# Start-up of layer 0: the split of x, the first weight tiles and the sum of squares redistributed over ScalarE, VectorE, GpSimd and TensorE

A Trainium2 kernel in raw Bass, reviewed for correctness before it was run.

## The reference

~~~python
import math
import jax, jax.numpy as jnp
from jax import lax
import numpy as np
D_MODEL = 1024
BATCH = 1
SEQ = 512
DEPTH = 2
D_MIX = D_MODEL
D_CONV = D_MIX // 2
CONV_WIDTH = 31
CONV_PAD = CONV_WIDTH // 2
HEAD_DIM = 64
N_Q_HEADS = (D_MIX - D_CONV) // HEAD_DIM
N_KV_HEADS = 2
GQA_GROUP = N_Q_HEADS // N_KV_HEADS
D_ATTN = N_Q_HEADS * HEAD_DIM
D_KV = N_KV_HEADS * HEAD_DIM
D_IN = 2 * D_CONV + D_ATTN + 2 * D_KV
WINDOW = 128
BLOCK = 128
D_FF = 2816
EPS = 1e-6
kernel_name = "hybrid_conformer_conv_swa_alibi_macaron"
def alibi_slopes(n_heads):
    return np.asarray([2.0 ** (-8.0 * (h + 1) / n_heads) for h in range(n_heads)], dtype=np.float32)
def rmsnorm(x, g):
    xf = x.astype(jnp.float32)
    y = xf * lax.rsqrt(jnp.mean(xf * xf, axis=-1, keepdims=True) + EPS)
    return (y * g.astype(jnp.float32)).astype(x.dtype)
def layernorm(x, g, b):
    xf = x.astype(jnp.float32)
    mu = jnp.mean(xf, axis=-1, keepdims=True)
    var = jnp.mean(jnp.square(xf - mu), axis=-1, keepdims=True)
    y = (xf - mu) * lax.rsqrt(var + EPS)
    return (y * g.astype(jnp.float32) + b.astype(jnp.float32)).astype(x.dtype)
def swiglu(x, w_gate, w_up, w_down):
    return (jax.nn.silu(x @ w_gate) * (x @ w_up)) @ w_down
def conformer_conv(u, conv_w, conv_b, ln_g, ln_b):
    a, gate = jnp.split(u, 2, axis=-1)
    h = a * jax.nn.sigmoid(gate)
    h = lax.conv_general_dilated(
        h, conv_w[:, None, :].astype(h.dtype),
        window_strides=(1,), padding=[(CONV_PAD, CONV_PAD)],
        dimension_numbers=("NWC", "WIO", "NWC"),
        feature_group_count=D_CONV) + conv_b
    h = layernorm(h, ln_g, ln_b)
    return jax.nn.silu(h)
def windowed_gqa_sink(q, k, v, sink):
    B, S, _ = q.shape
    nb = S // BLOCK
    q = q.reshape(B, nb, BLOCK, N_KV_HEADS, GQA_GROUP, HEAD_DIM)
    pad = ((0, 0), (WINDOW, WINDOW), (0, 0))
    kp = jnp.pad(k, pad).reshape(B, nb + 2, BLOCK, N_KV_HEADS, HEAD_DIM)
    vp = jnp.pad(v, pad).reshape(B, nb + 2, BLOCK, N_KV_HEADS, HEAD_DIM)
    kb = jnp.concatenate([kp[:, 0:nb], kp[:, 1:nb + 1], kp[:, 2:nb + 2]], axis=2)
    vb = jnp.concatenate([vp[:, 0:nb], vp[:, 1:nb + 1], vp[:, 2:nb + 2]], axis=2)
    scale = 1.0 / math.sqrt(HEAD_DIM)
    scores = jnp.einsum("bnqkgd,bnskd->bnkgqs", q, kb).astype(jnp.float32) * scale
    dist = (jnp.arange(BLOCK)[:, None] + BLOCK) - jnp.arange(3 * BLOCK)[None, :]
    key_pos = jnp.arange(nb)[:, None] * BLOCK - BLOCK + jnp.arange(3 * BLOCK)[None, :]
    valid = (jnp.abs(dist) <= WINDOW)[None] & ((key_pos >= 0) & (key_pos < S))[:, None, :]
    slopes = jnp.asarray(alibi_slopes(N_Q_HEADS)).reshape(N_KV_HEADS, GQA_GROUP)
    bias = -slopes[:, :, None, None] * jnp.abs(dist).astype(jnp.float32)
    scores = jnp.where(valid[None, :, None, None], scores + bias[None, None], -jnp.inf)
    sink_b = sink.astype(jnp.float32).reshape(N_KV_HEADS, GQA_GROUP)[None, None, :, :, None, None]
    m = jnp.maximum(jnp.max(scores, axis=-1, keepdims=True), sink_b)
    p = jnp.exp(scores - m)
    denom = jnp.sum(p, axis=-1, keepdims=True) + jnp.exp(sink_b - m)
    o = jnp.einsum("bnkgqs,bnskd->bnqkgd", (p / denom).astype(v.dtype), vb)
    return o.reshape(B, S, D_ATTN)
def setup_inputs(seed: int = 0) -> dict:
    key = jax.random.key(seed)
    ks = jax.random.split(key, 24)
    f32 = jnp.float32
    def nrm(k, shape, scale):
        return jax.random.normal(k, shape, f32) * scale
    def gain(k, shape):
        return 1.0 + 0.02 * jax.random.normal(k, shape, f32)
    return {
        "x": jax.random.normal(ks[0], (BATCH, SEQ, D_MODEL), f32),
        "ffn1_norm": gain(ks[1], (DEPTH, D_MODEL)),
        "ffn1_w_gate": nrm(ks[2], (DEPTH, D_MODEL, D_FF), D_MODEL ** -0.5),
        "ffn1_w_up": nrm(ks[3], (DEPTH, D_MODEL, D_FF), D_MODEL ** -0.5),
        "ffn1_w_down": nrm(ks[4], (DEPTH, D_FF, D_MODEL), D_FF ** -0.5),
        "mix_norm": gain(ks[5], (DEPTH, D_MODEL)),
        "w_in": nrm(ks[6], (DEPTH, D_MODEL, D_IN), D_MODEL ** -0.5),
        "conv_w": nrm(ks[7], (DEPTH, CONV_WIDTH, D_CONV), CONV_WIDTH ** -0.5),
        "conv_b": nrm(ks[8], (DEPTH, D_CONV), 0.01),
        "conv_ln_g": gain(ks[9], (DEPTH, D_CONV)),
        "conv_ln_b": nrm(ks[10], (DEPTH, D_CONV), 0.01),
        "attn_sink": nrm(ks[11], (DEPTH, N_Q_HEADS), 0.5),
        "out_norm_conv": gain(ks[12], (DEPTH, D_CONV)),
        "out_norm_attn": gain(ks[13], (DEPTH, D_ATTN)),
        "w_out": nrm(ks[14], (DEPTH, D_MIX, D_MODEL), D_MIX ** -0.5),
        "ffn2_norm": gain(ks[15], (DEPTH, D_MODEL)),
        "ffn2_w_gate": nrm(ks[16], (DEPTH, D_MODEL, D_FF), D_MODEL ** -0.5),
        "ffn2_w_up": nrm(ks[17], (DEPTH, D_MODEL, D_FF), D_MODEL ** -0.5),
        "ffn2_w_down": nrm(ks[18], (DEPTH, D_FF, D_MODEL), D_FF ** -0.5),
        "final_norm": gain(ks[19], (D_MODEL,)),
    }
def reference(x, ffn1_norm, ffn1_w_gate, ffn1_w_up, ffn1_w_down, mix_norm, w_in,
              conv_w, conv_b, conv_ln_g, conv_ln_b, attn_sink, out_norm_conv,
              out_norm_attn, w_out, ffn2_norm, ffn2_w_gate, ffn2_w_up, ffn2_w_down,
              final_norm):
    c0 = 2 * D_CONV
    c1 = c0 + D_ATTN
    c2 = c1 + D_KV
    for l in range(DEPTH):
        x = x + 0.5 * swiglu(rmsnorm(x, ffn1_norm[l]), ffn1_w_gate[l], ffn1_w_up[l], ffn1_w_down[l])
        h = rmsnorm(x, mix_norm[l])
        u = h @ w_in[l]
        y_conv = conformer_conv(u[..., :c0], conv_w[l], conv_b[l], conv_ln_g[l], conv_ln_b[l])
        y_attn = windowed_gqa_sink(u[..., c0:c1], u[..., c1:c2], u[..., c2:], attn_sink[l])
        y = jnp.concatenate([rmsnorm(y_conv, out_norm_conv[l]),
                             rmsnorm(y_attn, out_norm_attn[l])], axis=-1)
        x = x + y @ w_out[l]
        x = x + 0.5 * swiglu(rmsnorm(x, ffn2_norm[l]), ffn2_w_gate[l], ffn2_w_up[l], ffn2_w_down[l])
    return rmsnorm(x, final_norm)
_drawn_inputs = setup_inputs
def setup_inputs(seed=0):
    import zlib
    import numpy as np
    out = dict(_drawn_inputs(seed))
    spreads = {}
    factors = {'ffn1_norm': 4.496,
     'conv_b': 3.895,
     'conv_ln_g': 12.707,
     'conv_ln_b': 27.69,
     'out_norm_conv': 18.704,
     'out_norm_attn': 16.702,
     'ffn2_norm': 7.03,
     'final_norm': 8.002}
    for name, (base, spread) in spreads.items():
        noise = np.random.default_rng([zlib.crc32(name.encode()), seed]).standard_normal(out[name].shape)
        drawn = base * np.exp(spread * noise) if base else spread * noise
        out[name] = __import__('jax').numpy.asarray(drawn.astype(out[name].dtype))
    for name, factor in factors.items():
        out[name] = (out[name] * factor).astype(out[name].dtype)
    return out
~~~

## The kernel before

This version passed the check below.

Parts that the change does not touch are left out, as marked.

~~~python
import math
from contextlib import ExitStack
import numpy as np
import concourse.bass as bass
from concourse import mybir
P = 128
D_MODEL, SEQ, DEPTH, D_FF = 1024, 512, 2, 2816
D_CONV, CONV_WIDTH, HEAD_DIM = 512, 31, 64
N_Q_HEADS, N_KV_HEADS = 8, 2
GROUP = N_Q_HEADS // N_KV_HEADS
CONV_PAD = CONV_WIDTH // 2
EPS = 1e-6
MASKED = 1e30
ND = D_MODEL // P
NF = D_FF // P
NC = D_CONV // P
NB = SEQ // P
RING = 4
LINE = 64
BANKS = 4
DOWN = (6, 6, 5, 5)
assert sum(DOWN) == NF
IN_TILES = ["g0", "a0", "g1", "a1", "g2", "a2", "g3", "a3", "k", "q0", "q1", "q2", "q3", "v"]
IN_SLOTS = [(t,) for t in range(12)] + [(12, 0), (12, 1), (13, 0), (13, 1)]
IN_BANKS = [0, 1, 4, 5]
FIRST_BANKS = [4, 5, 6, 7, 1, 2, 3]
ZERO_AHEAD, ZERO_BETWEEN = 16, 2
ZERO_SQUARE, ZERO_ROOT = 3, 1
BY_POOL = 2
BY_VECTOR = 6
FFN_SLOTS, MIX_SLOTS = 2 * NF + 4 * ND, 24
LAYER_SLOTS = 2 * FFN_SLOTS + MIX_SLOTS
FFN_TURNS, MIX_TURNS = 2 * NF, 24
LAYER_TURNS = 2 * FFN_TURNS + MIX_TURNS
OUT_A_TURN, OUT_C_TURN = 16, 24
SCALED = [t for t, name in enumerate(IN_TILES) if name[0] in "gkq"]
assert LAYER_SLOTS % RING == 0 and LAYER_TURNS % BANKS == 0
STATS = ["ffn1", "mix", "mean", "var", "attn", "conv", "ffn2"]
ROOTS = ["ffn1", "mix", "var", "attn", "conv", "ffn2"]
BY_TOKEN = ["var", "attn", "conv"]
G_MIX, G_FFN2, G_NEXT = 0, 8, 16
CONV_W = 24
CONV_B = CONV_W + NC * CONV_WIDTH
LN_G, LN_B, G_CONV, G_ATTN = CONV_B + 4, CONV_B + 8, CONV_B + 12, CONV_B + 16
SINK = CONV_B + 20
N_PAR = SINK + N_Q_HEADS
ALU = mybir.AluOpType
ACT = mybir.ActivationFunctionType
# ... lines 49 to 56 left out
PROBS = 3
PT_SLOTS = 4
N_GROUPS = 2 * NB
N_UNITS = N_GROUPS * GROUP
UNITS = [(g, c) for g in range(N_GROUPS) for c in range(GROUP)]
LEAD = 3 * GROUP
SINK_AT = [0, 7, 15, 22]
DEN_IN = [0, 2, 4, 5]
RECIP_AT = [4, 13, 19, 24]
SPREAD_AT = [13, 21, 25, 31]
KEEP_AT = [14, 22, 26, 31]
EVICT_AT = [16, 22, 28, 32]
WEIGH_AT = {10: (0, 0), 11: (0, 1), 18: (1, 0), 19: (1, 1), 20: (1, 2), 26: (2, 0), 27: (2, 1), 28: (2, 2)}
# ... lines 70 to 78 left out
ATT = attention_turns()
ATT_BANK = [(6, 4, 5, 0)[k] if k < 4 else (6, 4, 5, 0)[k - 4] if k < 8 else (1, 6, 4, 5, 0)[(k - 8) % 5]
            for k in range(len(ATT))]
ATT_BANK[ATT["spread", NB - 1, 0]] = 6
TURNS = list(ATT)
ATT_BEFORE = [next((TURNS[j] for j in range(k - 1, -1, -1) if ATT_BANK[j] == ATT_BANK[k]), None)
              for k in range(len(ATT))]
V_TAPS = 21
P_TAPS = CONV_WIDTH - V_TAPS
V_ORDER = ([(0, t) for t in range(8)]
# ... lines 89 to 92 left out
V_NO = {tap: n for n, tap in enumerate(V_ORDER)}
V_SPREAD = [0, 0, 4, 5, 6, 6, 6, 6, 5, 5, 5, 5, 3, 2]
P_SPREAD = [0, 0, 2, 3, 3, 3, 3, 3, 3, 3, 3, 2, 2, 2]
LATE_PRODUCTS = range(0, 24, 3)
LATE_TAPS = [0, 1, 0, 1] + [1] * 16 + [2, 2, 2]
assert len(V_NO) == NC * V_TAPS and sum(V_SPREAD) + 2 + sum(LATE_TAPS) == NC * V_TAPS
assert sum(P_SPREAD) + len(LATE_PRODUCTS) == NC * P_TAPS
def encoder(nc, xT, first_gain, params, w_gu, w_down, w_in, w_out, out):
    with ExitStack() as ctx:
        def sb(name, shape, dt=F32, stack=ctx, align=32):
            return stack.enter_context(nc.sbuf_tensor(name, shape, dt, align_bytes=align))
        def sem(name):
            return ctx.enter_context(nc.semaphore(name))
# ... lines 106 to 154 left out
        probs = [prob[:, i] for i in range(2)]
        probs.append(work[:].rearrange("p m n -> p (m n)")[:, 0:GROUP * 3 * P]
                     .rearrange("p (c n) -> p c n", c=GROUP))
        channel_squares = [glu[:, c, CONV_PAD:CONV_PAD + SEQ] for c in range(NC)]
        squares = prob[:].rearrange("p a c n -> p (a c n)")[:, 0:NC * SEQ].rearrange("p (c n) -> p c n", c=NC)
        product = [sq, sq_sum, std]
        x_square = [sq, pool_taps]
        LN_BANK = [6, 3, 6, 2]
        channel_sum = pool_taps
        gate_scale = token_factors
        y_hi, y_lo = q_hi, q_lo
        with ExitStack() as region:
            result = sb("result", [P, ND, SEQ], F32, region)
            dist_int = sb("dist_int", [P, 3 * P], I32, region)
            dist_neg = sb("dist_neg", [P, 3 * P], F32, region)
        x_squares = result
        bank = [ctx.enter_context(nc.psum_tensor(f"bank{i}", [P, SEQ], F32)) for i in range(8)]
        side_bank = bank[7]
        conv_bank = [bank[2], bank[3]]
        landed = [sem(f"landed{i}") for i in range(RING)]
        gain_landed = sem("gain_landed")
        x_gained = sem("x_gained")
        x_high = sem("x_high")
        table_loaded = sem("table_loaded")
        x_landed = [sem(f"x_landed{i}") for i in range(4)]
        par_landed = sem("par_landed")
        hi_made = sem("hi_made")
        split = sem("split")
        used = sem("used")
        half_used = sem("half_used")
        evicted = sem("evicted")
        silu_made = sem("silu_made")
        h_made = sem("h_made")
        h_hi_made = sem("h_hi_made")
        h_split = sem("h_split")
        x_made = sem("x_made")
        x_summed = sem("x_summed")
        x_kept = sem("x_kept")
# ... lines 193 to 258 left out
        def sum_no(l, name):
            return l * 3 + ("ffn1", "mix", "ffn2").index(name)
        def spread_no(l, name):
            return l * len(BY_TOKEN) + BY_TOKEN.index(name)
        def scaled_no(l, t):
            return l * len(SCALED) + SCALED.index(t)
        def prep_no(l, which):
            return l * 3 + which
        def chunk(t, m):
            return t[:, m, :] if isinstance(m, int) else t[:, bass.ds(m, 1), :].rearrange("p o n -> p (o n)")
        def column(t, m):
            return t[:, m:m + 1] if isinstance(m, int) else t[:, bass.ds(m, 1)]
        FFNS = [(0, 0, 0, 0, "ffn1"), (FFN_SLOTS + MIX_SLOTS, FFN_TURNS + MIX_TURNS, NF, 2, "ffn2")]
        MIX_S, MIX_T = FFN_SLOTS, FFN_TURNS
        stat_bank = {"ffn1": side_bank, "mix": side_bank, "ffn2": side_bank, "attn": side_bank, "mean": bank[3], "var": bank[2], "conv": bank[3]}
        def gained_bank(m):
            return bank[FIRST_BANKS[m % len(FIRST_BANKS)]]
        def in_bank(t):
            return bank[IN_BANKS[t % BANKS]]
        def att_bank(turn, g, c):
            return bank[ATT_BANK[ATT[turn, g, c]]]
        V_SLOT = BANKS - 1
        block = ctx.enter_context(nc.Block())
        @block.sync
        def _(sp):
            def load(l, n, r, src, width):
                sp.wait_ge(split, slot_no(l, n) + 1)
                sp.dma_start(stage[:, r, 0:width], src).then_inc(landed[r], 16)
            def ffn_loads(l, which, base):
                with sp.Fori(0, 2 * NF // RING) as i:
                    for j in range(RING):
                        src = w_gu[bass.ds(l, 1), which, bass.ds(i * RING + j, 1)]
                        load(l, base + i * RING + j, j, src.rearrange("o t p n -> p (o t n)"), 8 * P)
                if which == 0:
                    sp.wait_ge(x_split, prep_no(l, 0) * ND + ND)
                    sp.dma_start(par[:], params[bass.ds(l, 1)].rearrange("o p n -> p (o n)")).then_inc(par_landed, 16)
                with sp.Fori(0, ND) as m:
# ... lines 296 to 312 left out
            for m in (2, 3, 4, 5, 0, 6, 7, 1):
                if m < BY_POOL:
                    sp.wait_ge(result_p, m + 1)
                else:
                    sp.wait_ge(result_v, m - BY_POOL + 1)
                sp.dma_start(out_v[:, m, :], result[:, m, :]).then_inc(stored, 16)
            sp.wait_ge(stored, 16 * ND)
        @block.gpsimd
        def _(pool):
            pool.sem_inc(split, 1)
            nc.gpsimd.iota(dist_int[:], pattern=[[-1, 3 * P]], base=P, channel_multiplier=1).then_inc(consts_p, 1)
            nc.gpsimd.memset(ident[:], 0.0).then_inc(consts_p, 1)
            pool.wait_ge(consts_p, 2)
            nc.gpsimd.affine_select(out=ident[:], in_=ident[:], compare_op=ALU.not_equal, fill=1.0, base=0,
                                    pattern=[[-1, P]], channel_multiplier=1).then_inc(consts_p, 1)
            pool.wait_ge(consts_v, 3)
            nc.gpsimd.affine_select(out=dist[:], in_=dist[:], compare_op=ALU.is_ge, fill=MASKED, base=0,
                                    pattern=[[1, 3 * P]], channel_multiplier=-1).then_inc(consts_p, 1)
            pool.wait_ge(consts_p, 4)
            nc.gpsimd.affine_select(out=dist[:], in_=dist[:], compare_op=ALU.is_ge, fill=MASKED, base=2 * P,
                                    pattern=[[-1, 3 * P]], channel_multiplier=1).then_inc(consts_p, 1)
            def low(l, n, r):
                pool.wait_ge(hi_made, slot_no(l, n) + 1)
                nc.gpsimd.tensor_tensor(w_lo[:, r, :], stage[:, r, :], w_hi[:, r, :].bitcast(F32),
                                        ALU.subtract).then_inc(split, 1)
            def add_square(prep, m, first=False, of=sq):
                pool.wait_ge(squared, prep * ND + m + 1)
                if not first:
                    pool.wait_ge(sq_added, prep * ND + m)
                start = zero[:, 0:1].to_broadcast([P, SEQ])
                nc.gpsimd.tensor_tensor(sq_sum[:], start if first else sq_sum[:], of[:],
                                        ALU.add).then_inc(sq_added, 1)
            def ffn_steps(l, base, next_prep, last):
                with pool.Fori(0, NF // 2) as i:
                    for j in range(4):
                        low(l, base + i * 4 + j + RING, j)
                at = base + 2 * NF
                for j in range(4):
                    low(l, at + RING + j, j)
                add_square(next_prep, 0, first=True)
                with pool.Fori(1, ND - 1) as m:
                    for j in range(4):
                        low(l, at + m * 4 + RING + j, j)
                    add_square(next_prep, m)
                if not last:
                    for j in range(4):
                        low(l, at + ND * 4 + j, j)
                    add_square(next_prep, ND - 1)
            pool.wait_ge(small_made, 1)
            pool.wait_ge(x_landed[2], 16)
            pool.sem_inc(split, RING - 1)
            with pool.Fori(0, DEPTH) as l:
                for j in range(RING):
                    low(l, j, j)
                add_square(prep_no(l, 0), ND - 1)
                ffn_steps(l, 0, prep_no(l, 1), last=False)
                def mix_low(s):
                    low(l, MIX_S + s + RING, s % RING)
                def add_products(first, count):
                    for n in range(first, first + count):
                        c, t = divmod(n, P_TAPS)
                        if t == 0:
                            continue
                        add = n - c - 1
                        if t > 1:
                            pool.wait_ge(tap_added, l * NC * (P_TAPS - 1) + add)
                        pool.wait_ge(tap_product, l * NC * P_TAPS + n + 1)
                        nc.gpsimd.tensor_tensor(y_conv[:, c, :], y_conv[:, c, :], product[add % 3][:],
                                                ALU.add).then_inc(tap_added, 1)
                def sink_args(b):
                    pool.wait_ge(scores_taken, l * N_UNITS + (b + 1) * 2 * GROUP)
                    nc.gpsimd.tensor_tensor(sink_arg[:, 2 * b:2 * b + 2, :].rearrange("p g c -> p (g c)"),
                                            neg_max[:, 2 * b:2 * b + 2, :].rearrange("p g c -> p (g c)"),
                                            par[:, SINK:SINK + N_Q_HEADS], ALU.add).then_inc(sink_ready, 1)
                def denominators(b):
                    pool.wait_ge(sink_exped, l * NB + b + 1)
                    pool.wait_ge(exped, l * N_UNITS + (b + 1) * 2 * GROUP)
                    nc.gpsimd.tensor_tensor(den[:, 2 * b:2 * b + 2, :].rearrange("p g c -> p (g c)"),
                                            p_sum[:, 2 * b:2 * b + 2, :].rearrange("p g c -> p (g c)"),
                                            sink_exp[:, 2 * b:2 * b + 2, :].rearrange("p g c -> p (g c)"),
                                            ALU.add).then_inc(den_made, 1)
                def add_channel(c):
                    pool.wait_ge(taps_merged, l * NC + c + 1)
                    if c > 1:
                        pool.wait_ge(channels_added, l * (NC - 1) + c - 1)
                    nc.gpsimd.tensor_tensor(channel_sum[:], y_conv[:, 0, :] if c == 1 else channel_sum[:],
                                            y_conv[:, c, :], ALU.add).then_inc(channels_added, 1)
# ... lines 400 to 425 left out
                for s in range(4):
                    low(l, MIX_S + 16 + s + RING, s % RING)
                    for m in (2 * s, 2 * s + 1):
                        pool.wait_ge(evicted, turn_no(l, MIX_T + OUT_A_TURN + m) + 1 + BANKS)
                        nc.gpsimd.tensor_tensor(x[:, m, :], x[:, m, :], work[:, m % BANKS, :],
                                                ALU.add).then_inc(x_half, 1)
# ... lines 432 to 435 left out
                ffn_steps(l, FFN_SLOTS + MIX_SLOTS, prep_no(l, 3), last=True)
            pool.wait_ge(x_weighted, BY_POOL)
            pool.wait_ge(factors_copied, 1)
            for m in range(BY_POOL):
                nc.gpsimd.tensor_tensor(result[:, m, :], work[:, m, :], std[:], ALU.mult).then_inc(result_p, 1)
        @block.scalar
        def _(act):
            def high(l, n, r, uses):
                act.wait_ge(landed[r], uses * 16 + 16)
                act.wait_ge(used, slot_no(l, n) + 1)
                nc.scalar.activation(w_hi[:, r, :], stage[:, r, :], ACT.Copy).then_inc(hi_made, 1)
            def uses_of(l, n, r):
                return l * (LAYER_SLOTS // RING) + n
            def root(l, name, by_token=False):
                act.wait_ge(stat_made, stat_no(l, name) + 1)
                act.wait_ge(rstd_made, root_no(l, name) + 1)
                to, source = (std_token[:], stat_bank[name][:, 0:NB]) if by_token else (std[:], stat_bank[name][:])
                count = D_CONV if name in ("attn", "var", "conv") else D_MODEL
                nc.scalar.activation(to, source, ACT.Sqrt, bias=eps[:], scale=1.0 / count).then_inc(std_made, 1)
            def high_sum(l, name):
                act.wait_ge(sq_added, (sum_no(l, name) + 1) * ND)
                nc.scalar.activation(sum_hi[:], sq_sum[:], ACT.Copy).then_inc(sum_high, 1)
            def ffn_steps(l, base, turns, name, last):
                high_sum(l, name)
# ... lines 460 to 470 left out
                        high(l, at + m * 4 + RING + j, j, uses_of(l, at // RING + 1 + m, 0))
                with act.Fori(0, ND - 1) as m:
                    down(m)
                if not last:
                    down(ND - 1)
            act.dma_start(gain0[:], first_gain).then_inc(gain_landed, 16)
            for i in range(4):
                act.dma_start(x[:, 2 * i:2 * i + 2, :],
                              xT.rearrange("(k p) n -> p k n", p=P)[:, 2 * i:2 * i + 2, :]).then_inc(x_landed[i], 16)
            act.wait_ge(small_made, 1)
            nc.scalar.activation(std_token[:, 0:1], zero[:], ACT.Copy).then_inc(table_loaded, 1)
            act.wait_ge(gain_landed, 16)
            for m in range(ND):
                if m % 2 == 0:
                    act.wait_ge(x_landed[m // 2], 16)
                if m >= len(FIRST_BANKS):
                    act.wait_ge(x_split, m - len(FIRST_BANKS) + 1)
                nc.scalar.activation(gained_bank(m)[:], x[:, m, :], ACT.Copy,
                                     scale=gain0[:, m:m + 1]).then_inc(x_gained, 1)
                if m >= BY_VECTOR:
                    act.wait_ge(x_gained, m + 1)
                    nc.scalar.activation(xs_hi[:, m, :], gained_bank(m)[:], ACT.Copy).then_inc(x_high, 1)
                if m == 1:
                    high(0, 0, 0, 0)
                elif m == 5:
                    high(0, 1, 1, 0)
            for l in range(DEPTH):
                for j in range(0 if l else 2, RING):
                    if l or j < RING - 1:
                        high(l, j, j, uses_of(l, 0, 0))
                if l == 0:
                    for m in range(ND):
                        to = x_squares[:, m, :] if m < ND - 1 else sq[:]
                        nc.scalar.activation(to, x[:, m, :], ACT.Square).then_inc(squared, 1)
                    high(0, RING - 1, RING - 1, 0)
                ffn_steps(l, 0, 0, "ffn1", last=False)
                def mix_high(s):
                    high(l, MIX_S + s + RING, s % RING, uses_of(l, (MIX_S + s) // RING + 1, 0))
                def tile_ready(t):
                    act.wait_ge(evicted, turn_no(l, MIX_T + t) + 1 + BANKS)
                def scaled_ready(t):
                    act.wait_ge(scaled, scaled_no(l, t) + 1)
                def gate_tanh(t):
                    scaled_ready(t)
                    nc.scalar.activation(in_bank(t)[:], in_bank(t)[:], ACT.Tanh, scale=0.5).then_inc(tanh_made, 1)
                def high_qk(t, hi):
                    scaled_ready(t)
                    nc.scalar.activation(hi, in_bank(t)[:], ACT.Copy).then_inc(qk_hi, 1)
                def high_k(t):
                    scaled_ready(t)
                    for kv in range(N_KV_HEADS):
                        rows = slice(HEAD_DIM * kv, HEAD_DIM * (kv + 1))
                        nc.scalar.activation(k_hi[rows, kv, :], in_bank(t)[rows, :], ACT.Copy).then_inc(qk_hi, 1)
                def exp_scores(g, c):
                    b, kv = divmod(g, 2)
# ... lines 526 to 535 left out
                def keep_factors(b):
                    act.wait_ge(factors_spread, l * NB + b + 1)
                    if b:
                        act.wait_ge(o_evicted, l * NB + b)
                    nc.scalar.activation(token_factors[:], att_bank("spread", b, 0)[:], ACT.Copy).then_inc(factors_kept, 1)
                def products(first, count):
                    for n in range(first, first + count):
                        c, t = divmod(n, P_TAPS)
# ... lines 544 to 549 left out
                        nc.scalar.activation(to, glu[:, c, V_TAPS + t:V_TAPS + t + SEQ], ACT.Copy,
                                             scale=par[:, at:at + 1]).then_inc(tap_product, 1)
                def keep_turned(g, c):
                    n = keys_of(g // 2)[1]
# ... lines 554 to 556 left out
                    src = att_bank("turned", g, c)[:, 0:n * P].rearrange("p (k q) -> p k q", q=P)
                    nc.scalar.activation(pt[:, g % PT_SLOTS, 0:n, c, :], src, ACT.Copy).then_inc(pt_made, 1)
                high_sum(l, "mix")
                root(l, "mix")
# ... lines 561 to 675 left out
        def _(dve):
# ... lines 677 to 713 left out
            def tile_summed(l, slot):
                dve.wait_ge(used, slot_no(l, slot) + 1 + RING)
            def scale_tile(b, w, inc=1):
                nc.vector.tensor_tensor(work[:, w, :], bank[b][:], rstd[:], ALU.mult).then_inc(evicted, inc)
            def own(l, turn):
                dve.wait_ge(evicted, turn_no(l, turn) + 1 + BANKS)
            def ffn_steps(l, base, turns, h_base, prep, name, gain_at, last=False):
                low_sum(l, name)
                recip(l, name)
                with dve.Fori(0, NF // 2) as i:
                    rstd_ready(l, name)
                    for j in range(2):
# ... lines 726 to 732 left out
                        nc.vector.tensor_tensor(work[:, 2 * j + 1, :], work[:, 2 * j, :], work[:, 2 * j + 1, :],
                                                ALU.mult).then_inc(h_made, 1)
                        dve.wait_ge(h_made, h_no + 1)
                        nc.vector.tensor_scalar(chunk(h_hi, f), work[:, 2 * j + 1, :], 1.0, None,
                                                ALU.mult).then_inc(h_hi_made, 1)
                        dve.wait_ge(h_hi_made, h_no + 1)
                        nc.vector.tensor_tensor(chunk(h_lo, f), work[:, 2 * j + 1, :], chunk(h_hi, f).bitcast(F32),
                                                ALU.subtract).then_inc(h_split, 1)
                dve.wait_ge(par_landed, l * 16 + 16)
                for m in range(ND):
# ... lines 743 to 747 left out
                    if last and m == ND - 1:
                        dve.wait_ge(squared, prep * ND + ND)
                    nc.vector.tensor_copy(x[:, m, :], new_x).then_inc(x_kept, 1)
                    if last:
                        if m < ND - 1:
                            dve.wait_ge(x_kept, no)
                            dve.wait_ge(sq_added, prep * ND + m)
                            nc.vector.tensor_tensor(sq[:], new_x, x[:, m, :], ALU.mult).then_inc(squared, 1)
                        continue
                    nc.vector.tensor_scalar(xs_hi[:, m, :], new_x, par[:, gain_at + m:gain_at + m + 1], None,
                                            ALU.mult).then_inc(x_hi_made, 1)
                    dve.wait_ge(x_kept, no)
                    dve.wait_ge(sq_added, prep * ND + m)
                    nc.vector.tensor_tensor(sq[:], new_x, x[:, m, :], ALU.mult).then_inc(squared, 1)
                    dve.wait_ge(x_hi_made, prep * ND + m + 1)
                    nc.vector.scalar_tensor_tensor(xs_lo[:, m, :], new_x, par[:, gain_at + m:gain_at + m + 1],
                                                   xs_hi[:, m, :].bitcast(F32), ALU.mult,
                                                   ALU.subtract).then_inc(x_split, 1)
            def high_x(m, gain, gain_at):
                nc.vector.tensor_scalar(chunk(xs_hi, m), chunk(x, m), column(gain, gain_at + m), None,
                                        ALU.mult).then_inc(x_hi_made, 1)
            for m in range(ND):
                if m < BY_VECTOR:
                    dve.wait_ge(x_gained, m + 1)
                    nc.vector.tensor_copy(xs_hi[:, m, :], gained_bank(m)[:]).then_inc(x_hi_made, 1)
                    dve.wait_ge(x_hi_made, m + 1)
                else:
                    dve.wait_ge(x_high, m - BY_VECTOR + 1)
                nc.vector.tensor_tensor(xs_lo[:, m, :], gained_bank(m)[:], xs_hi[:, m, :].bitcast(F32),
                                        ALU.subtract).then_inc(x_split, 1)
            dve.sem_inc(x_hi_made, ND - BY_VECTOR)
            for m in range(1, ND - 1):
                dve.wait_ge(squared, m + 1)
                if m > 1:
                    dve.wait_ge(sq_added, m)
                nc.vector.tensor_tensor(sq_sum[:], x_squares[:, 0, :] if m == 1 else sq_sum[:], x_squares[:, m, :],
                                        ALU.add).then_inc(sq_added, 2 if m == 1 else 1)
            for l in range(DEPTH):
                ffn_steps(l, 0, 0, 0, prep_no(l, 1), "ffn1", G_MIX)
                def turn(t):
                    return MIX_T + t
                def in_summed(t):
                    tile_summed(l, MIX_S + (t if t < 12 else 13 + 2 * (t - 12)))
                def out_summed(slot, m):
                    if m % 2:
                        tile_summed(l, MIX_S + slot + m // 2)
                    else:
                        dve.wait_ge(half_used, l * ND + (slot - 16) + m // 2 + 1)
                def own_tile(t):
                    own(l, turn(t))
                def scale_in_place(t):
                    in_summed(t)
                    to = in_bank(t)[:]
                    if IN_TILES[t][0] == "q":
                        c = int(IN_TILES[t][1])
                        nc.vector.scalar_tensor_tensor(to, to, q_scale[:, c:c + 1], rstd[:], ALU.mult,
                                                       ALU.mult).then_inc(scaled, 1)
                    else:
                        nc.vector.tensor_tensor(to, to, rstd[:], ALU.mult).then_inc(scaled, 1)
                def open_gate(t):
                    dve.wait_ge(tanh_made, l * NC + t // 2 + 1)
                    nc.vector.scalar_tensor_tensor(gate_scale[:], in_bank(t)[:], 1.0, rstd[:], ALU.add,
                                                   ALU.mult).then_inc(evicted, 1)
                def gated(t):
                    in_summed(t)
                    own_tile(t - 1)
                    nc.vector.scalar_tensor_tensor(glu[:, t // 2, CONV_PAD:CONV_PAD + SEQ], in_bank(t)[:], 0.5,
                                                   gate_scale[:], ALU.mult, ALU.mult).then_inc(evicted, 1)
                def low_k(t):
                    for kv in range(N_KV_HEADS):
                        rows = slice(HEAD_DIM * kv, HEAD_DIM * (kv + 1))
                        dve.wait_ge(qk_hi, l * (NC + 2) + kv + 1)
                        nc.vector.tensor_tensor(k_lo[rows, kv, :], in_bank(t)[rows, :], k_hi[rows, kv, :].bitcast(F32),
                                                ALU.subtract).then_inc(*((evicted, 1) if kv else (k_padded, 1)))
                def low_q(t, c):
                    hi, lo = q_hi[:, c, :], q_lo[:, c, :]
                    dve.wait_ge(qk_hi, l * (NC + 2) + c + 3)
                    nc.vector.tensor_tensor(lo, in_bank(t)[:], hi.bitcast(F32), ALU.subtract).then_inc(evicted, 1)
                def taps(first, count):
                    for n in range(first, first + count):
                        c, t = V_ORDER[n]
# ... lines 829 to 838 left out
                        else:
                            dve.wait_ge(tapped, l * NC * V_TAPS + V_NO[c, t - 1] + 1)
                            nc.vector.scalar_tensor_tensor(to, h, w, to, ALU.mult, ALU.add).then_inc(tapped, 1)
                def merge(c):
                    dve.wait_ge(tapped, l * NC * V_TAPS + V_NO[c, V_TAPS - 1] + 1)
# ... lines 844 to 1031 left out
            dve.wait_ge(x_kept, DEPTH * 2 * ND)
            dve.wait_ge(spread, spread_no(DEPTH, "var") + 1)
            for m in range(BY_POOL, ND):
                nc.vector.scalar_tensor_tensor(result[:, m, :], x[:, m, :], par[:, G_NEXT + m:G_NEXT + m + 1],
                                               side_bank[:], ALU.mult, ALU.mult).then_inc(result_v, 1)
        @block.tensor
        def _(pe):
            pe.sem_inc(used, RING)
            def triple(to, wh, wl, mh, ml, first, last):
                nc.tensor.matmul(to, wh, mh, start=first, stop=False)
                nc.tensor.matmul(to, wh, ml, start=False, stop=False)
                return nc.tensor.matmul(to, wl, mh, start=False, stop=last)
            def weights(r, i):
                at = slice(i * P, (i + 1) * P)
                return w_hi[:, r, at], w_lo[:, r, at]
            def take(l, n):
                pe.wait_ge(split, slot_no(l, n) + 1 + RING)
            def open_bank(l, turn):
                pe.wait_ge(evicted, turn_no(l, turn) + 1)
            def statistic(name, of):
                nc.tensor.matmul(stat_bank[name][:], ones[:], of, start=True, stop=True).then_inc(stat_made, 1)
            def x_statistic(l, name):
                pe.wait_ge(sum_split, sum_no(l, name) + 1)
                every = ones_r[:]
                nc.tensor.matmul(stat_bank[name][:], every, sum_hi[:], start=True, stop=False)
                nc.tensor.matmul(stat_bank[name][:], every, sum_lo[:], start=False, stop=True).then_inc(stat_made, 1)
            def sum_tokens(to, of):
                for b in range(NB):
                    last = nc.tensor.matmul(to[:, b:b + 1], of[:, b * P:(b + 1) * P], ones[:, 0:1],
                                            start=True, stop=True)
                last.then_inc(stat_made, 1)
            def spread_factors(l, name, to=None):
                pe.wait_ge(rstd_made, root_no(l, name) + 2)
                to, factors = to or stat_bank[name], rstd_token[:, int(name != "var"), :]
# ... lines 1066 to 1068 left out
                last.then_inc(spread, 1)
            def model_tile(l, n, r, turn, b, prep=None, part=(0, ND), between=None):
                first, end = part
                take(l, n)
                if first == 0:
                    open_bank(l, turn)
                    if prep is not None:
                        pe.wait_ge(x_split, prep * ND + BANKS + 1)
                for k in range(first, end):
                    if prep is not None:
                        pe.wait_ge(x_split, prep * ND + k + 1)
                    last = triple(bank[b][:], *weights(r, k - first), xs_hi[:, k, :], xs_lo[:, k, :], k == 0,
                                  k == ND - 1)
                    if k == end - 1:
                        last.then_inc(used, 1)
                    if between and k in between:
                        between[k]()
            def add_zeros(to, count, start):
                for n in range(count):
                    nc.tensor.matmul(to[:, 0:P], zero[:].to_broadcast([P, P]), ident[:], start=start, stop=start)
            def first_tiles(turn):
                def high_part(j, k):
                    wh = weights(j, k)[0]
                    nc.tensor.matmul(bank[j][:], wh, xs_hi[:, k, :], start=k == 0, stop=False)
                    nc.tensor.matmul(bank[j][:], wh, xs_lo[:, k, :], start=False, stop=False)
                open_bank(0, turn)
                pe.wait_ge(small_made, 1)
                add_zeros(bank[0], ZERO_AHEAD, True)
                pe.wait_ge(hi_made, 1)
                for k in range(ND):
                    pe.wait_ge(x_split, k + 1)
                    high_part(0, k)
                    if k < ND // 2:
                        add_zeros(bank[0], ZERO_BETWEEN, False)
                    if k == ND // 2:
                        open_bank(0, turn + 1)
                        pe.wait_ge(hi_made, 2)
                    if k >= ND // 2:
                        high_part(1, 2 * k - ND)
                        high_part(1, 2 * k - ND + 1)
                for j in range(2):
                    take(0, j)
                    for k in range(ND):
                        last = nc.tensor.matmul(bank[j][:], weights(j, k)[1], xs_hi[:, k, :], start=False,
                                                stop=k == ND - 1)
                    last.then_inc(used, 1)
            def ffn_steps(l, base, turns, h_base, prep, name, next_prep):
                first = l == 0 and name == "ffn1"
                if first:
                    first_tiles(turns)
                for j in range(2 * int(first), 4):
                    model_tile(l, base + j, j, turns + j, j, prep if j == 0 else None,
                               between={7 if first else 4: lambda: x_statistic(l, name)} if j == 2 else None)
                with pe.Fori(1, NF // 2) as i:
                    for j in range(4):
                        model_tile(l, base + i * 4 + j, j, turns + i * 4 + j, j)
                for m in range(ND):
                    if m < BANKS:
                        open_bank(l, turns + 2 * NF + m)
                    else:
                        bank_left = squared if l == DEPTH - 1 and name == "ffn2" else x_split
                        pe.wait_ge(bank_left, next_prep * ND + m - BANKS + 1)
                    f = 0
                    for n, count in enumerate(DOWN):
                        take(l, base + 2 * NF + m * 4 + n)
                        pe.wait_ge(h_split, l * 2 * NF + h_base + f + count)
                        for k in range(count):
                            last = triple(bank[m % BANKS][:], *weights(n, k), h_hi[:, f, :], h_lo[:, f, :], f == 0,
                                          f == NF - 1)
                            f += 1
                        last.then_inc(used, 1)
            pe.wait_ge(consts_v, 1)
            pe.wait_ge(consts_p, 3)
            for l in range(DEPTH):
                ffn_steps(l, 0, 0, 0, prep_no(l, 0), "ffn1", prep_no(l, 1))
                def in_tile(t, between=None):
                    model_tile(l, MIX_S + t, t % RING, MIX_T + t, IN_BANKS[t % BANKS], prep_no(l, 1) if t == 0 else None,
                               between=between)
# ... lines 1147 to 1324 left out
def kernel(**inputs):
# ... lines 1326 to 1361 left out
    args = [nc.dram_tensor(k, v.shape, mybir.dt.from_np(v.dtype), kind="ExternalInput").ap()
            for k, v in arrays.items()]
    out = nc.dram_tensor("out", (D_MODEL, SEQ), F32, kind="ExternalOutput").ap()
# ... lines 1365 to 1368 left out
~~~

## The change

The start of the kernel is reworked so that the first matmuls begin sooner. ScalarE writes the rounded high part of the scaled x straight to `xs_hi`, VectorE makes the low part and both halves of weight slot 0, and TensorE interleaves high-high, high-low and low-high products for tile 0. The squares of x go through four PSUM banks and VectorE adds them all into `sq_sum`. GpSimd's layer loop is unrolled so that layer 0 can skip the work that moved to VectorE.

~~~diff
--- before.py
+++ after.py
@@ -22,13 +22,13 @@
 assert sum(DOWN) == NF
 IN_TILES = ["g0", "a0", "g1", "a1", "g2", "a2", "g3", "a3", "k", "q0", "q1", "q2", "q3", "v"]
 IN_SLOTS = [(t,) for t in range(12)] + [(12, 0), (12, 1), (13, 0), (13, 1)]
 IN_BANKS = [0, 1, 4, 5]
-FIRST_BANKS = [4, 5, 6, 7, 1, 2, 3]
+SQUARE_BANKS = [4, 5, 6, 7]
 ZERO_AHEAD, ZERO_BETWEEN = 16, 2
+LOW_AT = 4
 ZERO_SQUARE, ZERO_ROOT = 3, 1
 BY_POOL = 2
-BY_VECTOR = 6
 FFN_SLOTS, MIX_SLOTS = 2 * NF + 4 * ND, 24
 LAYER_SLOTS = 2 * FFN_SLOTS + MIX_SLOTS
 FFN_TURNS, MIX_TURNS = 2 * NF, 24
 LAYER_TURNS = 2 * FFN_TURNS + MIX_TURNS
@@ -166,16 +166,13 @@
         with ExitStack() as region:
             result = sb("result", [P, ND, SEQ], F32, region)
             dist_int = sb("dist_int", [P, 3 * P], I32, region)
             dist_neg = sb("dist_neg", [P, 3 * P], F32, region)
-        x_squares = result
         bank = [ctx.enter_context(nc.psum_tensor(f"bank{i}", [P, SEQ], F32)) for i in range(8)]
         side_bank = bank[7]
         conv_bank = [bank[2], bank[3]]
         landed = [sem(f"landed{i}") for i in range(RING)]
         gain_landed = sem("gain_landed")
-        x_gained = sem("x_gained")
-        x_high = sem("x_high")
         table_loaded = sem("table_loaded")
         x_landed = [sem(f"x_landed{i}") for i in range(4)]
         par_landed = sem("par_landed")
         hi_made = sem("hi_made")
@@ -270,10 +267,10 @@
             return t[:, m:m + 1] if isinstance(m, int) else t[:, bass.ds(m, 1)]
         FFNS = [(0, 0, 0, 0, "ffn1"), (FFN_SLOTS + MIX_SLOTS, FFN_TURNS + MIX_TURNS, NF, 2, "ffn2")]
         MIX_S, MIX_T = FFN_SLOTS, FFN_TURNS
         stat_bank = {"ffn1": side_bank, "mix": side_bank, "ffn2": side_bank, "attn": side_bank, "mean": bank[3], "var": bank[2], "conv": bank[3]}
-        def gained_bank(m):
-            return bank[FIRST_BANKS[m % len(FIRST_BANKS)]]
+        def square_bank(m):
+            return bank[SQUARE_BANKS[(m - 1) % len(SQUARE_BANKS)]]
         def in_bank(t):
             return bank[IN_BANKS[t % BANKS]]
         def att_bank(turn, g, c):
             return bank[ATT_BANK[ATT[turn, g, c]]]
@@ -360,12 +357,15 @@
                     add_square(next_prep, ND - 1)
             pool.wait_ge(small_made, 1)
             pool.wait_ge(x_landed[2], 16)
             pool.sem_inc(split, RING - 1)
-            with pool.Fori(0, DEPTH) as l:
-                for j in range(RING):
+            pool.wait_ge(split, RING + 1)
+            pool.wait_ge(x_split, ND)
+            for l in range(DEPTH):
+                for j in range(0 if l else 1, RING):
                     low(l, j, j)
-                add_square(prep_no(l, 0), ND - 1)
+                if l:
+                    add_square(prep_no(l, 0), ND - 1)
                 ffn_steps(l, 0, prep_no(l, 1), last=False)
                 def mix_low(s):
                     low(l, MIX_S + s + RING, s % RING)
                 def add_products(first, count):
@@ -482,28 +482,29 @@
             act.wait_ge(gain_landed, 16)
             for m in range(ND):
                 if m % 2 == 0:
                     act.wait_ge(x_landed[m // 2], 16)
-                if m >= len(FIRST_BANKS):
-                    act.wait_ge(x_split, m - len(FIRST_BANKS) + 1)
-                nc.scalar.activation(gained_bank(m)[:], x[:, m, :], ACT.Copy,
-                                     scale=gain0[:, m:m + 1]).then_inc(x_gained, 1)
-                if m >= BY_VECTOR:
-                    act.wait_ge(x_gained, m + 1)
-                    nc.scalar.activation(xs_hi[:, m, :], gained_bank(m)[:], ACT.Copy).then_inc(x_high, 1)
-                if m == 1:
-                    high(0, 0, 0, 0)
-                elif m == 5:
-                    high(0, 1, 1, 0)
+                nc.scalar.activation(xs_hi[:, m, :], x[:, m, :], ACT.Copy,
+                                     scale=gain0[:, m:m + 1]).then_inc(x_hi_made, 1)
+            def square_x(m):
+                to = square_bank(m) if m else sq_sum
+                if m > len(SQUARE_BANKS):
+                    act.wait_ge(sq_added, m - len(SQUARE_BANKS) + 1)
+                nc.scalar.activation(to[:], x[:, m, :], ACT.Square).then_inc(squared, 1)
+            square_x(0)
+            act.wait_ge(hi_made, 1)
+            high(0, 1, 1, 0)
+            for m in range(1, 4):
+                square_x(m)
+            high(0, 2, 2, 0)
+            for m in range(4, 7):
+                square_x(m)
+            high(0, 3, 3, 0)
+            square_x(7)
             for l in range(DEPTH):
-                for j in range(0 if l else 2, RING):
-                    if l or j < RING - 1:
+                if l:
+                    for j in range(RING):
                         high(l, j, j, uses_of(l, 0, 0))
-                if l == 0:
-                    for m in range(ND):
-                        to = x_squares[:, m, :] if m < ND - 1 else sq[:]
-                        nc.scalar.activation(to, x[:, m, :], ACT.Square).then_inc(squared, 1)
-                    high(0, RING - 1, RING - 1, 0)
                 ffn_steps(l, 0, 0, "ffn1", last=False)
                 def mix_high(s):
                     high(l, MIX_S + s + RING, s % RING, uses_of(l, (MIX_S + s) // RING + 1, 0))
                 def tile_ready(t):
@@ -765,23 +766,21 @@
                                                    ALU.subtract).then_inc(x_split, 1)
             def high_x(m, gain, gain_at):
                 nc.vector.tensor_scalar(chunk(xs_hi, m), chunk(x, m), column(gain, gain_at + m), None,
                                         ALU.mult).then_inc(x_hi_made, 1)
+            dve.wait_ge(landed[0], 16)
+            nc.vector.tensor_scalar(w_hi[:, 0, :], stage[:, 0, :], 1.0, None, ALU.mult).then_inc(hi_made, 1)
             for m in range(ND):
-                if m < BY_VECTOR:
-                    dve.wait_ge(x_gained, m + 1)
-                    nc.vector.tensor_copy(xs_hi[:, m, :], gained_bank(m)[:]).then_inc(x_hi_made, 1)
-                    dve.wait_ge(x_hi_made, m + 1)
-                else:
-                    dve.wait_ge(x_high, m - BY_VECTOR + 1)
-                nc.vector.tensor_tensor(xs_lo[:, m, :], gained_bank(m)[:], xs_hi[:, m, :].bitcast(F32),
-                                        ALU.subtract).then_inc(x_split, 1)
-            dve.sem_inc(x_hi_made, ND - BY_VECTOR)
-            for m in range(1, ND - 1):
+                if m == LOW_AT:
+                    dve.wait_ge(hi_made, 1)
+                    nc.vector.tensor_tensor(w_lo[:, 0, :], stage[:, 0, :], w_hi[:, 0, :].bitcast(F32),
+                                            ALU.subtract).then_inc(split, 1)
+                split_x(0, m, gain0, 0)
+            for m in range(1, ND):
                 dve.wait_ge(squared, m + 1)
                 if m > 1:
                     dve.wait_ge(sq_added, m)
-                nc.vector.tensor_tensor(sq_sum[:], x_squares[:, 0, :] if m == 1 else sq_sum[:], x_squares[:, m, :],
+                nc.vector.tensor_tensor(sq_sum[:], sq_sum[:], square_bank(m)[:],
                                         ALU.add).then_inc(sq_added, 2 if m == 1 else 1)
             for l in range(DEPTH):
                 ffn_steps(l, 0, 0, 0, prep_no(l, 1), "ffn1", G_MIX)
                 def turn(t):
@@ -1086,40 +1085,50 @@
             def add_zeros(to, count, start):
                 for n in range(count):
                     nc.tensor.matmul(to[:, 0:P], zero[:].to_broadcast([P, P]), ident[:], start=start, stop=start)
             def first_tiles(turn):
-                def high_part(j, k):
-                    wh = weights(j, k)[0]
-                    nc.tensor.matmul(bank[j][:], wh, xs_hi[:, k, :], start=k == 0, stop=False)
-                    nc.tensor.matmul(bank[j][:], wh, xs_lo[:, k, :], start=False, stop=False)
+                def high_high(j, k):
+                    if j == 0:
+                        pe.wait_ge(x_hi_made, k + 1)
+                    nc.tensor.matmul(bank[j][:], weights(j, k)[0], xs_hi[:, k, :], start=k == 0, stop=False)
+                def high_low(j, k):
+                    if j == 0:
+                        pe.wait_ge(x_split, k + 1)
+                    nc.tensor.matmul(bank[j][:], weights(j, k)[0], xs_lo[:, k, :], start=False, stop=False)
+                def low_high(j, k):
+                    last = nc.tensor.matmul(bank[j][:], weights(j, k)[1], xs_hi[:, k, :], start=False, stop=k == ND - 1)
+                    if k == ND - 1:
+                        last.then_inc(used, 1)
                 open_bank(0, turn)
                 pe.wait_ge(small_made, 1)
                 add_zeros(bank[0], ZERO_AHEAD, True)
                 pe.wait_ge(hi_made, 1)
                 for k in range(ND):
-                    pe.wait_ge(x_split, k + 1)
-                    high_part(0, k)
-                    if k < ND // 2:
+                    high_high(0, k)
+                    if k == LOW_AT:
+                        take(0, 0)
+                        for done in range(LOW_AT):
+                            low_high(0, done)
+                    high_low(0, k)
+                    if k < LOW_AT:
                         add_zeros(bank[0], ZERO_BETWEEN, False)
-                    if k == ND // 2:
-                        open_bank(0, turn + 1)
-                        pe.wait_ge(hi_made, 2)
-                    if k >= ND // 2:
-                        high_part(1, 2 * k - ND)
-                        high_part(1, 2 * k - ND + 1)
-                for j in range(2):
-                    take(0, j)
-                    for k in range(ND):
-                        last = nc.tensor.matmul(bank[j][:], weights(j, k)[1], xs_hi[:, k, :], start=False,
-                                                stop=k == ND - 1)
-                    last.then_inc(used, 1)
+                    else:
+                        low_high(0, k)
+                open_bank(0, turn + 1)
+                pe.wait_ge(hi_made, 2)
+                for k in range(ND):
+                    high_high(1, k)
+                    high_low(1, k)
+                take(0, 1)
+                for k in range(ND):
+                    low_high(1, k)
             def ffn_steps(l, base, turns, h_base, prep, name, next_prep):
                 first = l == 0 and name == "ffn1"
                 if first:
                     first_tiles(turns)
                 for j in range(2 * int(first), 4):
                     model_tile(l, base + j, j, turns + j, j, prep if j == 0 else None,
-                               between={7 if first else 4: lambda: x_statistic(l, name)} if j == 2 else None)
+                               between={5 if first else 4: lambda: x_statistic(l, name)} if j == 2 else None)
                 with pe.Fori(1, NF // 2) as i:
                     for j in range(4):
                         model_tile(l, base + i * 4 + j, j, turns + i * 4 + j, j)
                 for m in range(ND):
~~~

## The check

The check is the build for the chip, then a run in the instruction-level simulator with its race detector on. The run must end, and the outputs must be finite and agree with the reference within bounds. The ways it can end:

A. it passes
B. a data race: two accesses to the same memory (SBUF, PSUM or DRAM) that nothing orders, a PSUM bank conflict among them
C. a semaphore race: a wait that different increments can meet, or an increment or clear that is not ordered with a wait and can change what the wait sees
D. deadlock or hang: instructions wait on each other for ever, whether the build finds the cycle, the simulator stops, or the run times out
E. NaN or inf turns up in an output or on the way
F. wrong values: finite, but they differ from the reference by more than the check allows
G. a read of memory that was never written or still holds another tile's data, or an access out of bounds
H. the build refuses the kernel: no space, an operand or instruction that the hardware rules do not allow, or a check of the builder such as low-precision accumulation
I. the chip stops the program with an error

## The review, before the run

**`split`: two engines now increment it.** This place deserves the least trust.
- Before, only GpSimd incremented `split`: +1 at once, +3 after `x_landed[2]`, then +1 per `low`.
- Now VectorE adds 1 at `m == LOW_AT`, after `split_x(0, 3)`. That depends on `landed[0]`, on VectorE's own `hi_made`, and presumably on `x_hi_made >= 4` (the body of `split_x` is not shown). ScalarE reaches 4 after `x_landed[0]` and `x_landed[1]`.
- GpSimd's `pool.sem_inc(split, RING - 1)` depends on `small_made` and `x_landed[2]`. No visible line puts one increment before the other. `pool.wait_ge(split, RING + 1)` comes after the +3, so it orders only the later `low` increments.
- The values run 1, 4, 5 if GpSimd is first and 1, 2, 5 if VectorE is first. SP's load of slot 1 waits for `split >= 2`, so either increment can release it.
- The data survive both orders. `stage[:, 1]` is fresh. Slot 4's load and `take(0, 0)` both need 5, which takes every increment.
- Timing probably puts GpSimd first, but timing is not an order. A detector that asks which increment meets a wait has a case here. `dve.wait_ge(split, RING)` before the increment would close it.

**`hi_made`: ordered.** VectorE adds the first, and `act.wait_ge(hi_made, 1)` precedes `high(0, 1, 1, 0)`. ScalarE then reaches 2, 3 and 4.

**`x_hi_made`: ordered.** ScalarE adds eight. VectorE's own increments for the next preparation follow `split_x(0, 7)`, which should wait for 8.

**`squared` and `sq_added`: counts hold.**
- VectorE adds 2 and then six times 1, which makes 8. `high_sum` waits for 8.
- GpSimd skips its last add in layer 0. Its next one needs `squared >= 9`, which VectorE raises much later.

**Square banks: safe.**
- m = 1..7 use banks 4, 5, 6, 7, 4, 5, 6.
- m = 5 waits for `sq_added >= 2`, m = 6 for 3, m = 7 for 4. Each is the add that read the bank before.
- m = 0 writes `sq_sum`, and VectorE's first add waits for `squared >= 2`.
- Bank 7 goes to `x_statistic` only after `sum_split`, hence after all adds.
- TensorE is in banks 0 to 3 meanwhile.

**First tiles: accumulation holds.**
- Bank 0 starts at `high_high(0, 0)` and stops at `low_high(0, 7)`. Low products 0..3 run at k = 4 and 4..7 run in step, so each runs once.
- The added zeros keep `start=False`.
- `used` rises on the last matmul of each slot, so the reload of `w_hi[:, 0]` at `used >= 5` is safe.
- Tile 1 waits for `hi_made >= 2` and `split >= 6`.

**VectorE's weight split: safe.** It waits for `landed[0]`, and for `hi_made >= 1` before reading back `w_hi`. `tensor_scalar` by 1.0 is the rounding already used for `h_hi`.

**Deadlock: none found.**
- ScalarE makes all eight `xs_hi` before it needs any add.
- VectorE's adds need squares 0 and 1, which need `landed[1]`, hence GpSimd's +3 or VectorE's +1 on `split`.
- GpSimd's wait on `x_split >= 8` does not depend on its own lows.
- The wait on `sum_split` in `x_statistic` at k = 5 of tile 2 needs ScalarE and VectorE, and through `landed[3]` GpSimd's +3 on `split`, but none of GpSimd's lows.

**Unrolled GpSimd loop: safe.** The index helpers already take integers from the other engines' Python loops.

**Numerics and operands: safe.** The products keep the same three terms. Each VectorE add reads one PSUM input, and ScalarE writes fp32 to PSUM.

**Unseen:** `split_x` is not in the shown lines. The last three arguments match `high_x`, so it is probably defined earlier. A missing name would stop the build.

Chances: A 0.34, B 0.05, C 0.51, D 0.03, E 0.01, F 0.02, G 0.01, H 0.02, I 0.01.

Forecast: C

## The result

The version failed with a semaphore race.

~~~text
SemaphoreRace: SP (I-10045) waits for semaphore $112 split >= 2, which can be met by DVE (I-2734) (incremented it to 2) and also by Pool (I-575) (incremented it to 5): on hardware the wait may pass after either.
~~~

## The repair

A later version passed the same check. Against the failing version:

~~~diff
--- before.py
+++ after.py
@@ -167,18 +167,19 @@
             result = sb("result", [P, ND, SEQ], F32, region)
             dist_int = sb("dist_int", [P, 3 * P], I32, region)
             dist_neg = sb("dist_neg", [P, 3 * P], F32, region)
         bank = [ctx.enter_context(nc.psum_tensor(f"bank{i}", [P, SEQ], F32)) for i in range(8)]
         side_bank = bank[7]
         conv_bank = [bank[2], bank[3]]
         landed = [sem(f"landed{i}") for i in range(RING)]
         gain_landed = sem("gain_landed")
         table_loaded = sem("table_loaded")
+        first_low = sem("first_low")
         x_landed = [sem(f"x_landed{i}") for i in range(4)]
         par_landed = sem("par_landed")
         hi_made = sem("hi_made")
         split = sem("split")
         used = sem("used")
         half_used = sem("half_used")
         evicted = sem("evicted")
         silu_made = sem("silu_made")
         h_made = sem("h_made")
@@ -352,19 +353,20 @@
                         low(l, at + m * 4 + RING + j, j)
                     add_square(next_prep, m)
                 if not last:
                     for j in range(4):
                         low(l, at + ND * 4 + j, j)
                     add_square(next_prep, ND - 1)
             pool.wait_ge(small_made, 1)
             pool.wait_ge(x_landed[2], 16)
             pool.sem_inc(split, RING - 1)
-            pool.wait_ge(split, RING + 1)
+            pool.wait_ge(first_low, 1)
+            pool.sem_inc(split, 1)
             pool.wait_ge(x_split, ND)
             for l in range(DEPTH):
                 for j in range(0 if l else 1, RING):
                     low(l, j, j)
                 if l:
                     add_square(prep_no(l, 0), ND - 1)
                 ffn_steps(l, 0, prep_no(l, 1), last=False)
                 def mix_low(s):
                     low(l, MIX_S + s + RING, s % RING)
@@ -767,19 +769,19 @@
             def high_x(m, gain, gain_at):
                 nc.vector.tensor_scalar(chunk(xs_hi, m), chunk(x, m), column(gain, gain_at + m), None,
                                         ALU.mult).then_inc(x_hi_made, 1)
             dve.wait_ge(landed[0], 16)
             nc.vector.tensor_scalar(w_hi[:, 0, :], stage[:, 0, :], 1.0, None, ALU.mult).then_inc(hi_made, 1)
             for m in range(ND):
                 if m == LOW_AT:
                     dve.wait_ge(hi_made, 1)
                     nc.vector.tensor_tensor(w_lo[:, 0, :], stage[:, 0, :], w_hi[:, 0, :].bitcast(F32),
-                                            ALU.subtract).then_inc(split, 1)
+                                            ALU.subtract).then_inc(first_low, 1)
                 split_x(0, m, gain0, 0)
             for m in range(1, ND):
                 dve.wait_ge(squared, m + 1)
                 if m > 1:
                     dve.wait_ge(sq_added, m)
                 nc.vector.tensor_tensor(sq_sum[:], sq_sum[:], square_bank(m)[:],
                                         ALU.add).then_inc(sq_added, 2 if m == 1 else 1)
             for l in range(DEPTH):
                 ffn_steps(l, 0, 0, 0, prep_no(l, 1), "ffn1", G_MIX)
@@ -1099,19 +1101,19 @@
                     if k == ND - 1:
                         last.then_inc(used, 1)
                 open_bank(0, turn)
                 pe.wait_ge(small_made, 1)
                 add_zeros(bank[0], ZERO_AHEAD, True)
                 pe.wait_ge(hi_made, 1)
                 for k in range(ND):
                     high_high(0, k)
                     if k == LOW_AT:
-                        take(0, 0)
+                        pe.wait_ge(first_low, 1)
                         for done in range(LOW_AT):
                             low_high(0, done)
                     high_low(0, k)
                     if k < LOW_AT:
                         add_zeros(bank[0], ZERO_BETWEEN, False)
                     else:
                         low_high(0, k)
                 open_bank(0, turn + 1)
                 pe.wait_ge(hi_made, 2)
~~~

## Which parts matter

Each of these was run through the same check:

- only the part of the repair at lines 176 to 176 (from `x_landed = [sem(f"x_landed{i}") for i in range(4)]`) of the failing version: failed with a semaphore race, as before
- the repair without its part at lines 361 to 361 (from `pool.wait_ge(split, RING + 1)`) of the failing version: deadlocked ("DeadlockException: Deadlock detected! / simulate(): machine quiescent with 22 timeline(s) still parked — deadlock: /   core 0 I-10043: parked on SemWait { wait: SyncWait { sync_type: semaphore, id: 113, ant_name: Some("split"), wait_mode: sem_ge_reg, wait_value: None, wait_reg: Some("SP_tmp_68") }, receive_overhead_ns: 0 }")
- the repair without its part at lines 776 to 776 (from `ALU.subtract).then_inc(split, 1)`) of the failing version: failed with a semaphore race, as before
- the repair without its part at lines 1108 to 1108 (from `take(0, 0)`) of the failing version: passed the check

## Why

**The fault.** The semaphore `split` gained a second incrementing engine, and nothing orders the two engines' early increments.

- GpSimd begins with `pool.sem_inc(split, 1)`. Later it runs `pool.sem_inc(split, RING - 1)`, which adds 3 after `small_made` and `x_landed[2]`.
- VectorE now adds 1 at `m == LOW_AT`, where the subtraction into `w_lo[:, 0, :]` ends in `ALU.subtract).then_inc(split, 1)`.

The visible waits in front of VectorE's increment are `landed[0]` and `hi_made`; the body of `split_x` is left out above. None of the visible waits concerns GpSimd's +3.

Two sequences are therefore possible.

- VectorE first: 1, 2, 5. VectorE meets `split >= 2`, and GpSimd meets `split >= 5`.
- GpSimd first: 1, 4, 5. GpSimd meets `split >= 2`, and VectorE meets `split >= 5`.

Thresholds 3 and 4 are met by GpSimd's +3 in both cases. Thresholds 2 and 5 depend on the order. SP's `load` waits with `sp.wait_ge(split, slot_no(l, n) + 1)`, which is 2 for slot 1. The message names that wait. Its values, DVE to 2 and Pool to 5, are the first sequence.

`pool.wait_ge(split, RING + 1)` does not help. It stands after the +3, so it orders only GpSimd's later `low` increments.

**The repair.** A new semaphore, `first_low`, carries VectorE's completion.

- VectorE's subtraction now ends in `.then_inc(first_low, 1)`.
- GpSimd runs `pool.wait_ge(first_low, 1)` and then `pool.sem_inc(split, 1)`, after its own +3.

All the early increments of `split` now come from GpSimd in program order: 1, 4, 5. Each threshold has a single increment that meets it. This creates a real order, so it is a cure rather than a silencing of the check.

**What the runs of parts show.**

- The declaration of `first_low` alone still races; it changes nothing by itself.
- Without the change to VectorE's increment, the race remains.
- Without the change on GpSimd, the run deadlocks. VectorE signals `first_low`, and `split` stops at 4. In GpSimd's code order, `pool.wait_ge(split, RING + 1)` stands ahead of every `low`. GpSimd thus waits for a 5 that only its own later code could add to. SP's load of slot 4 also needs 5. The report shows a timeline parked on `split` with an SP register, but prints no wait value.
- Without the TensorE change from `take(0, 0)` to `pe.wait_ge(first_low, 1)`, the check passes. That line does not cure the fault. It lets TensorE wait on VectorE directly rather than through GpSimd's forwarded increment.

The repair needs the declaration, the VectorE line and the GpSimd lines together.

**Not settled.** The tool reported one wait. Whether it would also have flagged the waits for 5 is not shown. The review's alternative, `dve.wait_ge(split, RING)` before VectorE's increment, would fix the order as 1, 4, 5 by the code, but it was not run.

## On a chip

By the code, no wrong data is likely on a chip. The early pass at 2 only lets SP load slot 1 into a part of `stage` not yet used, and slot 4's load and `take(0, 0)` need 5, which takes all of the early increments in either order. The tool states that on hardware the wait may pass after either increment; no chip run is shown.

## The review in hindsight

The forecast was right, and the review named the exact wait that the tool reported. The deciding step was to write out both sequences, "1, 4, 5 if GpSimd is first and 1, 2, 5 if VectorE is first", and to conclude that "either increment can release" the load of slot 1. It also saw that `pool.wait_ge(split, RING + 1)` comes too late to order the +3.

There is one real flaw. "Timing probably puts GpSimd first" was a guess, and the tool's values, DVE to 2 and then Pool to 5, show that VectorE was first in the simulated run.

The review also read the waits for 5 only for data safety: "which takes every increment". Its own two sequences show that the last increment, the one that meets 5, changes engine with the order as well. A wait for 5 still cannot pass before both increments have come, so the review's reading of it holds; whether the tool would have flagged it is not shown.

## What to carry to other kernels

When work moves to another engine, check whether its completion increment still goes to a semaphore that the old engine also raises. Write out the values for every order that the waits permit; if a threshold is met by different increments in different orders, the check can refuse it, as it did here for `split >= 2`, even where the data survive. Give the new producer its own semaphore, and let the old owner wait for it and forward the count; change the signal and the forward together, since here one without the other raced or deadlocked. The DMA page of the Trainium skill, "DMA: Bandwidth & Descriptors", describes a related hazard in which another transfer's completions fill the count on a shared semaphore, and advises one semaphore per in-flight slot.
